# A change to a kernel

A Trainium2 kernel in Tile. Each change is traced through the code before it is run; then its result is given, and at the end why.

## The inputs

From the reference program:

~~~python
D_MODEL = 1024
BATCH = 1
SEQ = 256
DEPTH = 2
GRID_W = 64
Q_BLOCK = 128
HEAD_DIM = 64
ROPE_THETA = 10000.0
EPS = 1e-6
NEG_INF = -1e30
A_HEADS = 8
A_KV_HEADS = 2
B_HEADS = 8
B_BRANCHES = ((128, 1), (512, 4), (2048, 16))
NUM_BUCKETS = 32
REL_MAX_DISTANCE = 1024
C_HEADS = 16
C_Q_RANK = 256
C_KV_RANK = 128
C_NOPE_DIM = 64
C_ROPE_DIM = 32
C_V_DIM = 64
D_FF = 4 * D_MODEL
A_Q_W = A_HEADS * HEAD_DIM
A_KV_W = A_KV_HEADS * HEAD_DIM
B_W = B_HEADS * HEAD_DIM
AB_IN_W = A_Q_W + 2 * A_KV_W + 3 * B_W
AB_OUT_IN = A_Q_W + B_W
C_DOWN_W = C_Q_RANK + C_KV_RANK + C_ROPE_DIM
C_QK_DIM = C_NOPE_DIM + C_ROPE_DIM
C_OUT_IN = C_HEADS * C_V_DIM
N_EVEN = (DEPTH + 1) // 2
N_ODD = DEPTH // 2
kernel_name = "hybrid_gqa_dilated_mla_encoder"
_drawn_inputs = setup_inputs
def setup_inputs(seed: int = 0) -> dict:
    key = jax.random.key(seed)
    ks = jax.random.split(key, 20)
    f32 = jnp.float32
    def w(k, shape, fan_in):
        return jax.random.normal(k, shape, f32) * (fan_in ** -0.5)
    def g(k, shape):
        return 1.0 + 0.02 * jax.random.normal(k, shape, f32)
    return {
        "x": jax.random.normal(ks[0], (BATCH, SEQ, D_MODEL), f32),
        "norm_mix_g": g(ks[1], (DEPTH, D_MODEL)),
        "norm_mlp_g": g(ks[2], (DEPTH, D_MODEL)),
        "ab_w_in": w(ks[3], (N_EVEN, D_MODEL, AB_IN_W), D_MODEL),
        "a_q_norm_g": g(ks[4], (N_EVEN, HEAD_DIM)),
        "a_k_norm_g": g(ks[5], (N_EVEN, HEAD_DIM)),
        "ab_w_out": w(ks[6], (N_EVEN, AB_OUT_IN, D_MODEL), AB_OUT_IN),
        "rel_bias": 0.2 * jax.random.normal(ks[7], (NUM_BUCKETS, B_HEADS), f32),
        "c_w_down": w(ks[8], (N_ODD, D_MODEL, C_DOWN_W), D_MODEL),
        "c_q_norm_g": g(ks[9], (N_ODD, C_Q_RANK)),
        "c_kv_norm_g": g(ks[10], (N_ODD, C_KV_RANK)),
        "c_w_uq": w(ks[11], (N_ODD, C_Q_RANK, C_HEADS * C_QK_DIM), C_Q_RANK),
        "c_w_ukv": w(ks[12], (N_ODD, C_KV_RANK, C_HEADS * (C_NOPE_DIM + C_V_DIM)), C_KV_RANK),
        "c_w_out": w(ks[13], (N_ODD, C_OUT_IN, D_MODEL), C_OUT_IN),
        "mlp_w1": w(ks[14], (DEPTH, D_MODEL, D_FF), D_MODEL),
        "mlp_w2": w(ks[15], (DEPTH, D_FF, D_MODEL), D_FF),
        "final_norm_g": g(ks[16], (D_MODEL,)),
    }
def setup_inputs(seed=0):
    import zlib
    import numpy as np
    out = dict(_drawn_inputs(seed))
    spreads = {}
    factors = {'norm_mix_g': 7.994,
     'a_q_norm_g': 8.0,
     'a_k_norm_g': 8.0,
     'c_q_norm_g': 8.0,
     'c_kv_norm_g': 8.0,
     'final_norm_g': 2.841}
    for name, (base, spread) in spreads.items():
        noise = np.random.default_rng([zlib.crc32(name.encode()), seed]).standard_normal(out[name].shape)
        drawn = base * np.exp(spread * noise) if base else spread * noise
        out[name] = __import__('jax').numpy.asarray(drawn.astype(out[name].dtype))
    for name, factor in factors.items():
        out[name] = (out[name] * factor).astype(out[name].dtype)
    return out
~~~

## The kernel

This version passes the check below.

~~~python
import math
from contextlib import ExitStack
import numpy as np
import concourse.bass as bass
import concourse.tile as tile
from concourse import mybir
from concourse._compat import with_exitstack
F32 = mybir.dt.float32
F32R = mybir.dt.float32r
AF = mybir.ActivationFunctionType
OP = mybir.AluOpType
AX = mybir.AxisListType
PSUM = bass.MemoryType.PSUM
DRAM = bass.MemoryType.DRAM
P = 128
D = 1024
S = 256
NT = S // P
KT = D // P
GRID_W = 64
EPS = 1e-6
NEG = -1e30
HA = 8
HB = 8
HC = 16
DFF = 4096
CW = 2048
BRANCHES = ((128, 1), (512, 4), (2048, 16))
NUM_BUCKETS = 32
REL_MAX_DISTANCE = 1024
G_MIX, G_MLP, G_CQ, G_CKV = 0, 16, 32, 34
N_G = 35
R_AQ, R_AK, R_FIN = 0, 64, 128
N_R = 128 + D
K_COSA, K_SINA, K_CS, K_KR, K_ID, K_FLIP = 0, 128, 256, 512, 768, 896
N_K = 1024
def shape_constants():
    f = np.float32
    def inv_freq(dim):
        return np.power(f(10000.0), -np.arange(0, dim, 2, dtype=f) / f(dim), dtype=f)
    row = np.repeat(np.arange(S // GRID_W, dtype=f), GRID_W)
    col = np.tile(np.arange(GRID_W, dtype=f), S // GRID_W)
    ang = np.concatenate([row[:, None] * inv_freq(32)[None], col[:, None] * inv_freq(32)[None]], 1)
    cosa, sina = np.cos(ang, dtype=f), np.sin(ang, dtype=f)
    cosa = np.concatenate([cosa, cosa], 1)
    sina = np.concatenate([-sina, sina], 1)
    angc = np.arange(S, dtype=f)[:, None] * inv_freq(32)[None]
    cosc, sinc = np.cos(angc, dtype=f), np.sin(angc, dtype=f)
    cosc = np.concatenate([cosc, cosc], 1).T
    sinc = np.concatenate([-sinc, sinc], 1).T
    c = np.zeros((P, N_K), f)
    for t in range(NT):
        rows = slice(t * P, (t + 1) * P)
        c[:, K_COSA + 64 * t:K_COSA + 64 * t + 64] = cosa[rows]
        c[:, K_SINA + 64 * t:K_SINA + 64 * t + 64] = sina[rows]
    c[0:64, K_CS:K_CS + S] = 1.0
    c[64:96, K_CS:K_CS + S] = cosc
    c[96:128, K_CS:K_CS + S] = sinc
    c[:, K_KR:K_KR + S] = np.concatenate([sinc, sinc, cosc, cosc], 0)
    c[:, K_ID:K_ID + P] = np.eye(P, dtype=f)
    c[:, K_FLIP:K_FLIP + P] = np.eye(P, dtype=f)[::-1]
    d = np.arange(-(S - 1), S)
    nb = NUM_BUCKETS // 2
    exact = nb // 2
    n = np.abs(d)
    nf = np.maximum(n, 1).astype(f)
    large = exact + (np.log(nf / f(exact)) / f(math.log(REL_MAX_DISTANCE / exact))
                     * f(nb - exact)).astype(np.int32)
    bucket = np.where(d > 0, nb, 0) + np.where(n < exact, n, np.minimum(large, nb - 1))
    count = np.zeros(d.shape, np.int64)
    for w, dil in BRANCHES:
        count += (n % dil == 0) & (n <= (w // (2 * dil)) * dil)
    oh = np.zeros((NUM_BUCKETS + 1, 2 * S), f)
    oh[bucket, np.arange(len(d))] = 1.0
    oh[NUM_BUCKETS, :len(d)] = np.where(count > 0, np.log(np.maximum(count, 1)), NEG)
    oh[NUM_BUCKETS, len(d):] = NEG
    return c, oh
def weight_chunks():
    order = [("qA", 0), ("qA", 1), ("kvA", 0)]
    order += [("qkB", i) for i in range(4)] + [("vB", 0), ("vB", 1)]
    order += [("outA", i) for i in range(4)]
    for l in range(2):
        if l == 1:
            order += [("down", 0), ("down", 1), ("uq", 0), ("ukv", 0), ("uq", 1)]
            order += [("outC", i) for i in range(4)]
        for u in range(17):
            if u < 16:
                order.append((f"w1_{l}", u))
            if u > 0:
                order.append((f"w2_{l}", u - 1))
    return order
RAW_BUFS, W_BUFS, LEAD = 3, 8, 1
ORDER = weight_chunks()
N_CH = len(ORDER)
def pack_weights(ab_w_in, ab_w_out, c_w_down, c_w_uq, c_w_ukv, c_w_out, mlp_w1, mlp_w2):
    win, wout = ab_w_in[0], ab_w_out[0]
    def kmajor(w):
        r, c = w.shape
        return w.reshape(r // P, P, c).transpose(1, 0, 2).reshape(P, -1)
    perm = np.concatenate([np.arange(64) + 64 * h for j in range(4) for h in (j, j + 4)])
    qa = win[:, :512][:, perm]
    kva, qb, kb, vb = win[:, 512:768], win[:, 768:1280], win[:, 1280:1792], win[:, 1792:2304]
    wout = np.concatenate([wout[:512][perm], wout[512:]], 0)
    kr = c_w_down[0][:, 384:]
    krs = np.concatenate([kr[:, 16:], kr[:, :16]], 1)
    down = np.concatenate([c_w_down[0][:, :384], krs, krs, kr, kr], 1)
    uq = c_w_uq[0].reshape(256, HC, 96)
    uq = np.concatenate([uq, uq[:, :, 80:96], uq[:, :, 64:80]], 2).reshape(256, HC * 128)
    ukv = c_w_ukv[0].reshape(128, HC, 2, 64).transpose(0, 2, 1, 3).reshape(128, 2048)
    out = np.zeros((N_CH, P, CW), np.float32)
    for i, (name, j) in enumerate(ORDER):
        if name == "qA":
            a = kmajor(qa[512 * j:512 * j + 512])
        elif name == "kvA":
            a = kmajor(kva)
        elif name == "qkB":
            half, which = divmod(j, 2)
            a = kmajor((qb, kb)[which][:, 256 * half:256 * half + 256])
        elif name == "vB":
            a = kmajor(vb[512 * j:512 * j + 512])
        elif name in ("outA", "outC"):
            w = wout if name == "outA" else c_w_out[0]
            kh, c = divmod(j, 2)
            a = kmajor(w[512 * kh:512 * kh + 512, 512 * c:512 * c + 512])
        elif name == "down":
            a = kmajor(down[512 * j:512 * j + 512])
        elif name == "uq":
            a = kmajor(uq[:, 1024 * j:1024 * j + 1024])
        elif name == "ukv":
            a = ukv
        elif name.startswith("w1"):
            a = kmajor(mlp_w1[int(name[3])][:, 256 * j:256 * j + 256])
        else:
            a = kmajor(mlp_w2[int(name[3])][256 * j:256 * j + 256])
        out[i] = a
    return out
@with_exitstack
def encoder(ctx: ExitStack, tc: tile.TileContext, x, xt, wall, gcol, grow, const, onehot, relb, out):
    nc = tc.nc
    cp = ctx.enter_context(tc.tile_pool(name="cp", bufs=1))
    wp = ctx.enter_context(tc.tile_pool(name="wp", bufs=1))
    ap = ctx.enter_context(tc.tile_pool(name="ap", bufs=1))
    sp = ctx.enter_context(tc.tile_pool(name="sp", bufs=4))
    ps = ctx.enter_context(tc.tile_pool(name="ps", bufs=1, space=PSUM))
    dp = ctx.enter_context(tc.tile_pool(name="dp", bufs=1, space=DRAM))
    def psum(tag, bufs):
        return ps.tile([P, 512], F32, name=tag, tag=tag, bufs=bufs)
    def mm_bank():
        return psum("mm", 4)
    def s_bank():
        return psum("s", 2)
    def t_bank():
        return psum("pt", 1)
    def o_bank():
        return psum("o", 1)
    def small(n, bufs=4):
        return sp.tile([P, n], F32, name=f"sm{n}", tag=f"sm{n}", bufs=bufs)
    def work():
        return sp.tile([P, 512], F32, name="work", tag="work", bufs=6)
    def halves(z):
        return z.rearrange("p (m t) -> p m t", m=2)
    raws, parts, done = {}, {}, set()
    at = {"take": 0, "piece": 0, "quarter": 0}
    def load(i, pieces=1):
        if i >= N_CH:
            return
        raws[i] = wp.tile([P, CW], F32, name="raw", tag="raw", bufs=RAW_BUFS)
        for q in range(pieces):
            s = slice(q * CW // pieces, (q + 1) * CW // pieces)
            nc.sync.dma_start(raws[i][:, s], wall[i, :, s])
    def split_piece():
        i, q = divmod(at["piece"], 4)
        n = 2 if ORDER[i][0][0] == "w" and ORDER[i][1] > 0 else 1
        at["piece"] += n
        if q % 2 == 0:
            parts[i, q // 2] = [wp.tile([P, CW // 2], F32R, name=z, tag=z, bufs=W_BUFS) for z in ("whi", "wlo")]
        hi, lo = parts[i, q // 2]
        raw = raws[i][:, 512 * q:512 * (q + n)]
        s = slice(512 * (q % 2), 512 * (q % 2 + n))
        nc.scalar.copy(hi[:, s], raw)
        nc.vector.tensor_tensor(lo[:, s], raw, hi[:, s].bitcast(F32), op=OP.subtract)
        if q + n == 4:
            load(i + RAW_BUFS)
    def pump(n=2):
        for _ in range(n):
            p = at["piece"]
            if p >= 4 * N_CH or p >= at["quarter"] + LEAD:
                return
            if p % 4 == 0 and p // 4 >= 4 and p // 4 - 4 not in done:
                return
            split_piece()
    def quarter(n=2):
        at["quarter"] += 1
        pump(n)
    def take(name, j, n, whole=True):
        i = at["take"]
        assert ORDER[i] == (name, j), (ORDER[i], name, j)
        at["take"] += 1
        while whole and at["piece"] < 4 * i + 4:
            split_piece()
        def operand(k, c=slice(None)):
            half, kk = divmod(k, n // 2)
            return tuple(z.rearrange("p (k c) -> p k c", k=n // 2)[:, kk, c] for z in parts[i, half])
        return i, operand
    ALL = slice(None)
    def cols(i, n=P):
        return slice(i * n, i * n + n)
    def mm3(out, a, b, first, last):
        (ah, al), (bh, bl) = a, b
        nc.tensor.matmul(out, ah, bh, start=first, stop=False)
        nc.tensor.matmul(out, ah, bl, start=False, stop=False)
        nc.tensor.matmul(out, al, bh, start=False, stop=last)
    def pair(z, *idx):
        return z[0][idx], z[1][idx]
    def tok(z, k, t):
        return pair(z, ALL, k, cols(t))
    g = cp.tile([P, N_G], F32, name="g")
    nc.sync.dma_start(g, gcol)
    warm = small(1)
    nc.vector.memset(warm, 0.0)
    nc.scalar.activation(warm, warm, AF.Exp)
    xT = ap.tile([P, KT, S], F32, name="xT", tag="OT0")
    xt_v = xt.rearrange("(k p) t -> p k t", p=P)
    def load_x(a, b):
        nc.sync.dma_start(xT[:, a:b], xt_v[:, a:b])
    raws[0] = wp.tile([P, CW], F32, name="raw", tag="raw", bufs=RAW_BUFS)
    for a, b, q in ((0, 1, 0), (1, 2, 1), (2, 4, 2), (4, 8, 4)):
        load_x(a, b)
        for q in range(q, min(b, 4)):
            nc.sync.dma_start(raws[0][:, cols(q, 512)], wall[0, :, cols(q, 512)])
    load(1, 2)
    load(2)
    kc = cp.tile([P, N_K], F32, name="kc")
    xh = cp.tile([P, NT, D], F32, name="xh")
    nc.sync.dma_start(kc, const)
    ident, flip = kc[:, K_ID:K_ID + P], kc[:, K_FLIP:K_FLIP + P]
    junk = cp.tile([P, 512], F32, name="junk")
    mhalf = cp.tile([P, 16], F32, name="mhalf")
    nc.gpsimd.memset(mhalf, -0.5)
    ones = cp.tile([P, P], F32, name="ones")
    nc.gpsimd.memset(ones, 1.0)
    hT = [ap.tile([P, KT, S], F32R, name=f"hT{i}", tag=f"hT{i}") for i in range(2)]
    def rsqrt(u, n, dst):
        y, z = (small(16)[:, :n] for _ in range(2))
        if len(u.shape) == 3:
            y, z, dst = (v.rearrange("p (t h) -> p t h", t=u.shape[1]) for v in (y, z, dst))
            m = mhalf[:, :n].rearrange("p (t h) -> p t h", t=u.shape[1])
        else:
            m = mhalf[:, :n]
        nc.gpsimd.tensor_tensor(y, u, m, op=OP.pow)
        nc.gpsimd.tensor_tensor(z, y, y, op=OP.mult)
        nc.gpsimd.tensor_tensor(z, z, u, op=OP.mult)
        nc.gpsimd.tensor_scalar(z, z, -0.5, 1.5, op0=OP.mult, op1=OP.add)
        nc.gpsimd.tensor_tensor(dst, y, z, op=OP.mult)
    def mean_square(name):
        part, u = small(4), cp.tile([P, NT], F32, name=f"u{name}")
        for t in range(NT):
            for c in range(2):
                nc.scalar.activation(junk, xh[:, t, cols(c, 512)], AF.Square,
                                     accum_out=part[:, 2 * c + t:2 * c + t + 1])
        nc.gpsimd.tensor_tensor(u, part[:, 0:2], part[:, 2:4], op=OP.add)
        nc.gpsimd.tensor_scalar(u, u, 1.0 / D, EPS, op0=OP.mult, op1=OP.add)
        return u
    def row_scales(bank, which, columns):
        for t in range(NT):
            dg = sp.tile([P, P], F32, name="dg", tag="dg", bufs=2)
            nc.vector.tensor_scalar(dg, ident, columns(t), None, op0=OP.mult)
            nc.tensor.matmul(bank[:, which * S + t * P:which * S + t * P + P], ones, dg, start=True, stop=True)
    def attention(heads, fill, dst):
        n = len(heads)
        sb, prob, sums, pts = {}, {}, {}, {}
        def scores(h):
            if h < n:
                sb[h] = s_bank()
                heads[h]["scores"](sb[h])
        def maxima(h):
            if h < n:
                prob[h] = sp.tile([P, NT, S], F32, name="prob", tag="prob", bufs=3)
                sums[h] = small(2)
                heads[h]["max"](h, sb[h], prob[h])
        def exps(h):
            if h < n:
                heads[h]["exp"](h, sb.pop(h), prob[h], sums[h])
        def norm(h):
            if h < n:
                r = small(2)
                nc.vector.reciprocal(r, sums[h])
                for i in range(NT):
                    nc.vector.tensor_scalar(prob[h][:, i], prob[h][:, i], r[:, i:i + 1], None, op0=OP.mult)
        scores(0)
        fill(-1, 0)
        maxima(0)
        exps(0)
        scores(1)
        fill(-1, 1)
        norm(0)
        maxima(1)
        exps(1)
        def values(j):
            ob = o_bank()
            for c in range(NT):
                for s in range(2):
                    nc.tensor.matmul(ob[64 * s:64 * s + 64, :S], heads[2 * j + s]["v"](c), pts[2 * j + s][:, cols(c, S)],
                                     start=c == 0, stop=c == NT - 1)
            nc.scalar.copy(dst[0][:, j], ob[:, :S])
            nc.vector.tensor_tensor(dst[1][:, j], ob[:, :S], dst[0][:, j].bitcast(F32), op=OP.subtract)
        for h in range(n):
            flipped = heads[h]["flip"]
            pt = t_bank()
            for c in range(NT):
                for i in range(NT):
                    q = NT - 1 - i if flipped else i
                    nc.tensor.transpose(pt[:, c * S + q * P:c * S + q * P + P], prob[h][:, i, cols(c)],
                                        flip if flipped else ident)
            pts[h] = sp.tile([P, 512], F32, name="pts", tag="pts", bufs=3)
            nc.scalar.copy(pts[h], pt)
            scores(h + 2)
            norm(h + 1)
            fill(h, 0)
            if h % 2 == 0 and h > 0:
                values(h // 2 - 1)
            maxima(h + 2)
            fill(h, 1)
            exps(h + 2)
        fill(n, 0)
        values(n // 2 - 1)
    def scaled_softmax(scale, nscale):
        nb = {}
        def mx(h, sb, p):
            m, nb[h] = small(2), small(2)
            nc.vector.reduce_max(m, halves(sb), axis=AX.X)
            nc.vector.tensor_tensor(nb[h], m, nscale, op=OP.mult)
        def ex(h, sb, p, l):
            for i in range(NT):
                nc.scalar.activation(p[:, i], sb[:, cols(i, S)], AF.Exp, bias=nb[h][:, i:i + 1],
                                     scale=scale[:, i:i + 1], accum_out=l[:, i:i + 1])
        return {"max": mx, "exp": ex, "flip": False}
    def residual(acc, t, c, scale=None):
        dst = xh[:, t, cols(c, 512)]
        with tc.high_priority():
            if scale is None:
                nc.vector.tensor_tensor(dst, acc, dst, op=OP.add)
            else:
                nc.vector.scalar_tensor_tensor(dst, acc, scale, dst, op0=OP.mult, op1=OP.add)
    def turn(c, t, gbase):
        with tc.high_priority():
            pt = t_bank()
            for q in range(4):
                nc.tensor.transpose(pt[:, cols(q)], xh[:, t, cols(4 * c + q)], ident)
            ks = slice(4 * c, 4 * c + 4)
            gt = work()
            gv, pv = (z.rearrange("p (k t) -> p k t", k=4) for z in (gt, pt))
            nc.vector.tensor_tensor(gv, pv, g[:, gbase + 4 * c:gbase + 4 * c + 4][:, :, None].to_broadcast([P, 4, P]),
                                    op=OP.mult)
            hi, lo = hT[0][:, ks, cols(t)], hT[1][:, ks, cols(t)]
            nc.scalar.copy(hi, gv)
            nc.vector.tensor_tensor(lo, gv, hi.bitcast(F32), op=OP.subtract)
    class Later:
        todo = None
        def put(self, *a):
            self.todo = a
        def flush(self):
            if self.todo is not None:
                turn(*self.todo)
                self.todo = None
    later = Later()
    def out_first(name, src, acc):
        for c in range(2):
            i, w = take(name, c, 4)
            acc[c] = [mm_bank() for _ in range(NT)]
            for k in range(4):
                for t in range(NT):
                    mm3(acc[c][t], tok(src, k, t), w(k), k == 0, False)
                if k == 3:
                    done.add(i)
                quarter()
                yield
    def out_second(name, src, acc, gbase):
        for c in range(2):
            i, w = take(name, 2 + c, 4)
            for t in range(NT):
                for k in range(4):
                    mm3(acc[c][t], tok(src, 4 + k, t), w(k), False, k == 3)
                    if k == 1:
                        quarter()
                        later.flush()
                if t == 1:
                    done.add(i)
                residual(acc[c][t], t, c)
                later.put(c, t, gbase)
                quarter()
    def mlp(l, final, store):
        h2, down_w = {}, {}
        acc = {}
        with tc.tile_pool(name=f"mlp{l}", bufs=3) as mp:
            if final:
                grw = mp.tile([P, D], F32, name="grw", bufs=1)
                nc.gpsimd.dma_start(grw, bass.AP(tensor=grow.tensor, offset=grow.offset + R_FIN,
                                                 ap=[[0, P], [1, D]]))
            def activate(u, banks):
                r = work()
                w = 512 // len(banks)
                for i, b in enumerate(banks):
                    nc.scalar.activation(r[:, cols(i, w)], b[:, :w], AF.Relu)
                nc.vector.tensor_tensor(r, r, r, op=OP.mult)
                hi = mp.tile([P, 2, S], F32R, name="h2h", tag="h2h")
                lo = mp.tile([P, 2, S], F32R, name="h2l", tag="h2l")
                nc.scalar.copy(hi, halves(r))
                nc.vector.tensor_tensor(lo, halves(r), hi.bitcast(F32), op=OP.subtract)
                h2[u] = (hi, lo)
            def rows(out, w, m, ks):
                for k in ks:
                    mm3(out, w(k, cols(m)), pair(hT, ALL, k), k == 0, k == 7)
            def up(u):
                i, w = take(f"w1_{l}", u, 8)
                hb = s_bank()
                for m in range(2):
                    for ks in (range(4), range(4, 8)):
                        rows(hb[:, cols(m, S)], w, m, ks)
                        if m == 1 and ks[0] == 4:
                            done.add(i)
                            activate(u, [hb])
                        quarter()
            def down(u, c, t):
                i, w = down_w[u]
                for k in range(2):
                    mm3(acc[c, t], tok(h2[u], k, t), w(k, cols(c, 512)), u + k == 0,
                        k == 1 and u == (14 if final and c == 1 else 15))
            first = [take(f"w1_{l}", 0, 8)]
            hb = [[s_bank() for _ in range(2)], [mm_bank() for _ in range(2)]]
            for ks in (range(4), range(4, 8)):
                for u in range(2):
                    if len(first) < 2 and u == 1:
                        first.append(take(f"w1_{l}", 1, 8))
                    for m in range(2):
                        rows(hb[u][m][:, :S], first[u][1], m, ks)
                        if m == 1 and ks[0] == 4:
                            done.add(first[u][0])
                            activate(u, hb[u])
                        quarter()
                        later.flush()
            rs2 = cp.tile([P, NT], F32, name=f"rs2{l}")
            nc.vector.reciprocal(rs2, mean_square(f"m{l}"))
            for c in range(2):
                for t in range(NT):
                    acc[c, t] = mm_bank()
            for u in range(2, 16):
                down_w[u - 2] = take(f"w2_{l}", u - 2, 2)
                for c in range(2):
                    for t in range(NT):
                        down(u - 2, c, t)
                        if (c, t) == (1, 1):
                            done.add(down_w[u - 2][0])
                        quarter()
                up(u)
            for u in (14, 15):
                down_w[u] = take(f"w2_{l}", u, 2)
            groups = [(c, t) for c in range(2) for t in range(NT)]
            if not final:
                for c, t in groups:
                    down(14, c, t)
                    quarter()
                    later.flush()
                    down(15, c, t)
                    if (c, t) == (1, 1):
                        done.update(down_w[u][0] for u in (14, 15))
                    residual(acc[c, t], t, c, rs2[:, t:t + 1])
                    later.put(c, t, G_MIX + KT)
                    quarter()
                return
            for t in range(NT):
                y = mp.tile([P, D], F32, name="y", tag="y", bufs=2)
                sq = small(4)
                def add(acc_part, lo, hi, t=t):
                    dst = xh[:, t, lo:hi]
                    nc.vector.scalar_tensor_tensor(dst, acc_part, rs2[:, t:t + 1], dst, op0=OP.mult, op1=OP.add)
                def finish(q, lo, hi, t=t, y=y, sq=sq):
                    nc.scalar.activation(junk[:, :hi - lo], xh[:, t, lo:hi], AF.Square, accum_out=sq[:, q:q + 1])
                    nc.vector.tensor_tensor(y[:, lo:hi], xh[:, t, lo:hi], grw[:, lo:hi], op=OP.mult)
                down(14, 0, t)
                down(15, 0, t)
                add(acc[0, t], 0, 512)
                down(14, 1, t)
                finish(0, 0, 512)
                add(acc[1, t], 512, D)
                for q in range(2):
                    last = s_bank()
                    i, w = down_w[15]
                    lo = 512 + S * q
                    for k in range(2):
                        mm3(last[:, :S], tok(h2[15], k, t), w(k, slice(lo, lo + S)), k == 0, k == 1)
                    add(last[:, :S], lo, lo + S)
                    finish(1 + q, lo, lo + S)
                    if q == 0:
                        u0, u1 = small(1), small(1)
                        nc.vector.tensor_tensor(u0, sq[:, 0:1], sq[:, 1:2], op=OP.add)
                        nc.vector.tensor_scalar(u0, u0, 1.0 / D, EPS, op0=OP.mult, op1=OP.add)
                nc.vector.tensor_scalar(u1, sq[:, 2:3], 1.0 / D, u0, op0=OP.mult, op1=OP.add)
                rf = small(1)
                rsqrt(u1, 1, rf)
                nc.scalar.activation(y[:, :512], y[:, :512], AF.Copy, scale=rf)
                nc.vector.tensor_scalar(y[:, 512:], y[:, 512:], rf, None, op0=OP.mult)
                nc.scalar.dma_start(store[cols(t), :512], y[:, :512])
                nc.sync.dma_start(store[cols(t), 512:], y[:, 512:])
    with tc.tile_pool(name="l0", bufs=1) as lp:
        qA = [lp.tile([P, 4, S], F32R, name=f"qA{s}") for s in range(2)]
        kdA = lp.tile([P, 2, S], F32R, name="kdA")
        klA = lp.tile([P, S], F32R, name="klA")
        vA = lp.tile([P, NT, P], F32, name="vA")
        qB = [lp.tile([P, 4, S], F32R, name=f"qB{s}") for s in range(2)]
        kdB = lp.tile([P, HB, S], F32R, name="kdB")
        klB = lp.tile([P, 4, S], F32R, name="klB")
        vB = lp.tile([P, NT, 512], F32, name="vB")
        tab = lp.tile([P, 4, NT, 64], F32, name="tab")
        rs_b = lp.tile([P, S], F32, name="rs_b")
        fq = lp.tile([P, HA, NT], F32, name="fq")
        nfq = lp.tile([P, HA, NT], F32, name="nfq")
        rs0 = lp.tile([P, NT], F32, name="rs0")
        rq0 = lp.tile([P, NT], F32, name="rq0")
        gaq = lp.tile([P, P], F32, name="gaq")
        rb = lp.tile([NUM_BUCKETS + 1, HB], F32, name="rb")
        OT = [ap.tile([P, KT, S], F32R, name=f"OT{i}", tag=f"OT{i}") for i in range(2)]
        nc.gpsimd.dma_start(gaq, bass.AP(tensor=grow.tensor, offset=grow.offset, ap=[[0, P], [1, P]]))
        oh = sp.tile([P, 512], F32, name="oh", tag="prob", bufs=3)
        nc.gpsimd.dma_start(oh[:NUM_BUCKETS + 1, :], onehot)
        nc.vector.memset(rb, 1.0)
        nc.gpsimd.dma_start(rb[:NUM_BUCKETS, :], relb)
        acc = [mm_bank() for _ in range(NT)]
        with tc.manual_schedule():
            for j in range(2):
                i, w = take("qA", j, 4, whole=False)
                for k in range(4):
                    kk = 4 * j + k
                    gc = g[:, G_MIX + kk:G_MIX + kk + 1]
                    nc.scalar.activation(hT[0][:, kk], xT[:, kk], AF.Copy, scale=gc)
                    nc.vector.scalar_tensor_tensor(hT[1][:, kk], xT[:, kk], gc, hT[0][:, kk].bitcast(F32),
                                                   op0=OP.mult, op1=OP.subtract)
                    split_piece()
                    for t in range(NT):
                        mm3(acc[t], tok(hT, kk, t), w(k), kk == 0, kk == 7)
                    at["quarter"] += 1
                done.add(i)
                if j == 0:
                    nc.sync.dma_start(xh, x.rearrange("(t p) d -> p t d", p=P))
            lines = o_bank()
            nc.tensor.matmul(lines[:HB, :], rb, oh[:NUM_BUCKETS + 1, :], start=True, stop=True)
            line_d = dp.tile([HB, 2 * S], F32, name="line_d")
            ls = sp.tile([P, 512], F32, name="ls", tag="pts", bufs=3)
            nc.scalar.copy(ls[:HB, :], lines[:HB, :])
            nc.gpsimd.dma_start(line_d, ls[:HB, :])
        i, w = take("kvA", 0, 8)
        acckv = [mm_bank() for _ in range(NT)]
        for q in range(4):
            for k in (2 * q, 2 * q + 1):
                for t in range(NT):
                    mm3(acckv[t][:, :S], tok(hT, k, t), w(k), k == 0, k == 7)
            if q == 3:
                done.add(i)
            quarter()
        bias = {}
        def load_bias(j):
            bias[j] = lp.tile([P, 2, 3 * P], F32, name="bias", tag="bias", bufs=2)
            nc.gpsimd.dma_start(bias[j], bass.AP(tensor=line_d.tensor, offset=line_d.offset + 4 * S * j,
                                                 ap=[[1, P], [2 * S, 2], [1, 3 * P]]))
        def rope_a(a, src, heads, i, t):
            b = work()
            v = src.rearrange("p (h e) -> p h e", e=64)
            av, bv = (z[:, :64 * heads].rearrange("p (h e) -> p h e", e=64) for z in (a, b))
            cs, sn = tab[:, i, t], tab[:, i + 1, t]
            nc.vector.tensor_tensor(av, v, cs[:, None, :].to_broadcast([P, heads, 64]), op=OP.mult)
            nc.vector.tensor_tensor(bv[:, :, 0:32], v[:, :, 32:64],
                                    sn[:, None, 0:32].to_broadcast([P, heads, 32]), op=OP.mult)
            nc.vector.tensor_tensor(bv[:, :, 32:64], v[:, :, 0:32],
                                    sn[:, None, 32:64].to_broadcast([P, heads, 32]), op=OP.mult)
            nc.vector.tensor_tensor(a, a, b[:, :64 * heads], op=OP.add)
        def stack(dst, src, col):
            for s in range(2):
                own, other = cols(s, 64), cols(1 - s, 64)
                nc.scalar.copy(dst[s][own, col[0], col[1]], src[own])
                nc.vector.tensor_tensor(dst[s][other, col[0], col[1]], src[own],
                                        dst[s][own, col[0], col[1]].bitcast(F32), op=OP.subtract)
        def mixer_a():
            sums = sp.tile([P, NT, 10], F32, name="sums", tag="sums", bufs=1)
            for t in range(NT):
                sq, sk = work(), work()
                nc.scalar.activation(sq, acc[t], AF.Square)
                nc.scalar.activation(sk[:, :P], acckv[t][:, :P], AF.Square)
                nc.vector.reduce_sum(sums[:, t, 0:8], sq.rearrange("p (h e) -> p h e", e=64), axis=AX.X)
                nc.vector.reduce_sum(sums[:, t, 8:10], sk[:, :P].rearrange("p (h e) -> p h e", e=64), axis=AX.X)
                yield
            for r, (gi, t) in enumerate((a, b) for a in range(2) for b in range(NT)):
                cs, sn = kc[:, K_COSA + 64 * t:K_COSA + 64 * t + 64], kc[:, K_SINA + 64 * t:K_SINA + 64 * t + 64]
                gv = gaq[:, cols(gi, 64)]
                nc.gpsimd.tensor_tensor(tab[:, 2 * gi, t], cs, gv, op=OP.mult)
                nc.gpsimd.tensor_tensor(tab[:, 2 * gi + 1, t, 0:32], sn[:, 0:32], gv[:, 32:64], op=OP.mult)
                nc.gpsimd.tensor_tensor(tab[:, 2 * gi + 1, t, 32:64], sn[:, 32:64], gv[:, 0:32], op=OP.mult)
            u0 = mean_square("a")
            eu = small(2)
            nc.gpsimd.tensor_scalar(eu, u0, EPS, None, op0=OP.mult)
            rsqrt(u0, NT, rs0)
            nc.gpsimd.tensor_scalar(rq0, rs0, 0.125, None, op0=OP.mult)
            rk, f = small(4), sp.tile([P, NT, 8], F32, name="fa", tag="fa", bufs=1)
            for t in range(NT):
                nc.gpsimd.tensor_scalar(sums[:, t], sums[:, t], 1.0 / 64, eu[:, t:t + 1], op0=OP.mult, op1=OP.add)
            rsqrt(sums[:, :, 8:10], 4, rk)
            yield
            for t in range(NT):
                rsqrt(sums[:, t, 0:8], 8, f[:, t])
            nc.gpsimd.tensor_scalar(fq, f.rearrange("p t h -> p h t"), 0.125, None, op0=OP.mult)
            nc.gpsimd.tensor_scalar(nfq, f.rearrange("p t h -> p h t"), -0.125, None, op0=OP.mult)
            yield
            kr = sp.tile([P, NT, P], F32, name="kr", tag="pts", bufs=3)
            for t in range(NT):
                qr = sp.tile([P, 512], F32, name="qr", tag="prob", bufs=3)
                rope_a(qr, acc[t], HA, 0, t)
                pt = t_bank()
                for j in range(4):
                    nc.tensor.transpose(pt[:, cols(j)], qr[:, cols(j)], ident)
                stack(qA, pt.rearrange("p (j q) -> p j q", j=4), (ALL, cols(t)))
                yield
            for t in range(NT):
                rope_a(kr[:, t], acckv[t][:, :P], 2, 2, t)
                for gq in range(2):
                    nc.vector.tensor_scalar(kr[:, t, cols(gq, 64)], kr[:, t, cols(gq, 64)],
                                            rk[:, 2 * t + gq:2 * t + gq + 1], None, op0=OP.mult)
                nc.scalar.activation(vA[:, t], acckv[t][:, P:2 * P], AF.Copy, scale=rs0[:, t:t + 1])
            pk = o_bank()
            for t in range(NT):
                nc.tensor.transpose(pk[:, cols(t)], kr[:, t], ident)
            for s in range(2):
                own, other = cols(s, 64), cols(1 - s, 64)
                nc.scalar.copy(kdA[own, s], pk[own, :S])
                nc.scalar.copy(kdA[other, s], pk[own, :S])
                nc.vector.tensor_tensor(klA[own], pk[own, :S], kdA[own, s].bitcast(F32), op=OP.subtract)
            yield
            rsp = o_bank()
            row_scales(rsp, 0, lambda t: rs0[:, t:t + 1])
            nc.scalar.copy(rs_b, rsp[:, :S])
        def qk_b(half, bank):
            i, w = take("qkB", 2 * half, 8)
            pb = bank()
            q = work()
            for t in range(NT):
                for z in range(2):
                    for k in range(4 * z, 4 * z + 4):
                        mm3(pb[:, cols(t, S)], tok(hT, k, t), w(k), k == 0, k == 7)
                    if t + z == 2:
                        done.add(i)
                    quarter()
                    yield
            i, w = take("qkB", 2 * half + 1, 8)
            kb = bank()
            for m in range(2):
                for z in range(2):
                    for k in range(4 * z, 4 * z + 4):
                        mm3(kb[:, cols(m, S)], w(k, cols(m)), pair(hT, ALL, k), k == 0, k == 7)
                    if m + z == 2:
                        done.add(i)
                    if m == 1 and z == 0:
                        for t in range(NT):
                            nc.scalar.activation(q[:, cols(t, S)], pb[:, cols(t, S)], AF.Copy, scale=rq0[:, t:t + 1])
                    quarter()
                    yield
            pt = bank()
            for m in range(2):
                for t in range(NT):
                    nc.tensor.transpose(pt[:, m * S + t * P:m * S + t * P + P],
                                        q[:, t * S + m * P:t * S + m * P + P], flip)
            two = slice(2 * half, 2 * half + 2)
            stack(qB, halves(pt), (two, ALL))
            kf = work()
            nc.vector.tensor_tensor(halves(kf), halves(kb), rs_b[:, None, :].to_broadcast([P, 2, S]), op=OP.mult)
            for s in range(2):
                own, other = cols(s, 64), cols(1 - s, 64)
                hs = slice(4 * half + s, 4 * half + s + 3, 2)
                nc.scalar.copy(kdB[own, hs], halves(kf[own]))
                nc.scalar.copy(kdB[other, hs], halves(kf[own]))
                nc.vector.tensor_tensor(klB[own, two], halves(kf[own]), kdB[own, hs].bitcast(F32), op=OP.subtract)
            yield
        def v_b():
            va = [mm_bank() for _ in range(NT)]
            for j in range(2):
                i, w = take("vB", j, 4)
                for k in range(4):
                    for t in range(NT):
                        mm3(va[t], tok(hT, 4 * j + k, t), w(k), j + k == 0, j * 4 + k == 7)
                    if k == 3:
                        done.add(i)
                    quarter()
                    yield
            for t in range(NT):
                nc.scalar.activation(vB[:, t], va[t], AF.Copy, scale=rs0[:, t:t + 1])
            yield
        side = mixer_a()
        for _ in qk_b(0, s_bank):
            next(side, None)
        for _ in side:
            pass
        def scores_two(q, kd, kl, s, j, order):
            own = cols(s, 64)
            def f(sb):
                for i in range(NT):
                    o = sb[:, cols(i, S)]
                    nc.tensor.matmul(o, q[s][:, j, cols(order[i])], kd, start=True, stop=False)
                    nc.tensor.matmul(o, q[s][own, j, cols(order[i])], kl, start=False, stop=True)
            return f
        def head_a(h):
            j, s = divmod(h, 2)
            return {"scores": scores_two(qA, kdA[:, s], klA[cols(s, 64)], s, j, (0, 1)),
                    "v": lambda c: vA[:, c, cols(s, 64)],
                    **scaled_softmax(fq[:, 2 * j + s], nfq[:, 2 * j + s])}
        def head_b(h):
            j, s = divmod(h, 2)
            nb = {}
            def mx(n, sb, p):
                m, nb[0] = small(2), small(2)
                for i in range(NT):
                    nc.vector.tensor_tensor_reduce(
                        out=p[:, i], in0=sb[:, cols(i, S)], in1=bias[j][:, s, i * P:i * P + S],
                        op0=OP.add, op1=OP.max, scale=1.0, scalar=-3.0e38, accum_out=m[:, i:i + 1])
                nc.vector.tensor_scalar(nb[0], m, -1.0, None, op0=OP.mult)
                if s == 1 and j < 2:
                    load_bias(j + 2)
            def ex(n, sb, p, l):
                for i in range(NT):
                    nc.scalar.activation(p[:, i], p[:, i], AF.Exp, bias=nb[0][:, i:i + 1],
                                         accum_out=l[:, i:i + 1])
            return {"scores": scores_two(qB, kdB[:, h], klB[cols(s, 64), j], s, j, (1, 0)), "max": mx, "exp": ex,
                    "v": lambda c: vB[:, c, cols(h, 64)], "flip": True}
        oacc = {}
        for j in range(2):
            load_bias(j)
        def filler():
            yield from qk_b(1, mm_bank)
            yield from v_b()
            yield "second"
            yield from out_first("outA", OT, oacc)
        fl = filler()
        phase = [0]
        def fill(h, part):
            if phase[0] == 0:
                n = 1 if h < 7 else 100
            else:
                n = 1 if part == 0 or h >= 14 else 0
            if h < 0:
                n = 1
            for _ in range(n):
                r = next(fl, None)
                if r == "second":
                    phase[0] = 1
                    return
                if r is None and n == 100:
                    return
        attention([head_a(h) for h in range(HA)] + [head_b(h) for h in range(HB)], fill, OT)
        for _ in fl:
            pass
    out_second("outA", OT, oacc, G_MLP)
    mlp(0, False, None)
    with tc.tile_pool(name="l1", bufs=1) as lp:
        cqT = [lp.tile([P, 2, S], F32R, name=f"cqT{i}") for i in range(2)]
        ckT = [lp.tile([P, S], F32R, name=f"ckT{i}") for i in range(2)]
        qT = lp.tile([P, HC, S], F32, name="qT")
        kT = lp.tile([P, HC, S], F32, name="kT")
        vC = lp.tile([P, NT, D], F32, name="vC")
        kra = lp.tile([P, S], F32, name="kra")
        both = lp.tile([P, 2 * NT], F32, name="both")
        sc, nsc = both[:, :NT], both[:, NT:]
        OT = [ap.tile([P, KT, S], F32R, name=f"OT{i}", tag=f"OT{i}") for i in range(2)]
        M_CK, M_CQ0, M_CQ1, M_KR = 2, 0, 1, 3
        pd = {M_CK: s_bank(), M_CQ0: s_bank(), M_CQ1: mm_bank(), M_KR: mm_bank()}
        order = (M_CK, M_CQ0, M_CQ1, M_KR)
        sqs = sp.tile([P, 2, S], F32, name="sqs", tag="prob", bufs=3)
        ckg = sp.tile([P, 2, S], F32, name="ckg", tag="prob", bufs=3)
        def after_down(m):
            v = pd[m][:, :S]
            if m == M_KR:
                nc.scalar.copy(kra, v)
            elif m == M_CK:
                nc.scalar.activation(ckg[:, 0], v, AF.Copy, scale=g[:, G_CKV:G_CKV + 1])
                nc.scalar.activation(ckg[:, 1], v, AF.Square)
            else:
                gc = g[:, G_CQ + m:G_CQ + m + 1]
                nc.scalar.activation(cqT[0][:, m], v, AF.Copy, scale=gc)
                nc.vector.scalar_tensor_tensor(cqT[1][:, m], v, gc, cqT[0][:, m].bitcast(F32),
                                               op0=OP.mult, op1=OP.subtract)
                nc.scalar.activation(sqs[:, m], v, AF.Square)
        for j in range(2):
            i, w = take("down", j, 4)
            for n, m in enumerate(order):
                for k in range(4):
                    kk = 4 * j + k
                    mm3(pd[m][:, :S], w(k, cols(m)), pair(hT, ALL, kk), kk == 0, kk == 7)
                if n == 3:
                    done.add(i)
                if j == 1:
                    after_down(m)
                quarter()
                later.flush()
        def latent():
            u1 = mean_square("c")
            yield
            pm = o_bank()
            for t in range(NT):
                nc.tensor.matmul(pm[:, t:t + 1], ckg[:, 1, cols(t)], ones[:, 0:1], start=True, stop=True)
                for k in range(2):
                    nc.tensor.matmul(pm[:, 2 + t:3 + t], sqs[:, k, cols(t)], ones[:, 0:1], start=k == 0, stop=k == 1)
            uu, eu, f = small(6), small(2), small(6)
            nc.gpsimd.tensor_scalar(eu, u1, EPS, None, op0=OP.mult)
            nc.vector.scalar_tensor_tensor(uu[:, 0:2], pm[:, 0:2], 1.0 / 128, eu, op0=OP.mult, op1=OP.add)
            nc.vector.scalar_tensor_tensor(uu[:, 2:4], pm[:, 2:4], 1.0 / 256, eu, op0=OP.mult, op1=OP.add)
            nc.gpsimd.tensor_copy(uu[:, 4:6], u1)
            rsqrt(uu, 6, f)
            yield
            nc.gpsimd.tensor_scalar(sc, f[:, 2:4], 96.0 ** -0.5, None, op0=OP.mult)
            nc.gpsimd.tensor_scalar(nsc, f[:, 2:4], -(96.0 ** -0.5), None, op0=OP.mult)
            pr = t_bank()
            row_scales(pr, 0, lambda t: f[:, t:t + 1])
            ckf = work()
            nc.vector.tensor_tensor(ckf[:, :S], ckg[:, 0], pr[:, :S], op=OP.mult)
            nc.scalar.copy(ckT[0], ckf[:, :S])
            nc.vector.tensor_tensor(ckT[1], ckf[:, :S], ckT[0].bitcast(F32), op=OP.subtract)
            yield
            row_scales(pr, 1, lambda t: f[:, 4 + t:5 + t])
            tr, krb = work(), work()
            nc.vector.tensor_tensor(tr[:, :S], kc[:, K_KR:K_KR + S], pr[:, S:], op=OP.mult)
            nc.vector.tensor_tensor(krb[64:128, :S], kra[0:64], tr[0:64, :S], op=OP.mult)
            nc.vector.tensor_tensor(kra[64:128], kra[64:128], tr[64:128, :S], op=OP.mult)
            nc.vector.tensor_tensor(kra[64:128], kra[64:128], krb[64:128, :S], op=OP.add)
            yield
        def q_up(j):
            i, w = take("uq", j, 2)
            for hp in range(4):
                pb = mm_bank()
                for m in range(2):
                    for k in range(2):
                        mm3(pb[:, cols(m, S)], w(k, cols(2 * hp + m)), pair(cqT, ALL, k), k == 0, k == 1)
                if hp == 3:
                    done.add(i)
                quarter()
                h = 8 * j + 2 * hp
                nc.vector.tensor_tensor(qT[:, h:h + 2], halves(pb),
                                        kc[:, None, K_CS:K_CS + S].to_broadcast([P, 2, S]), op=OP.mult)
                yield
        side = latent()
        for _ in q_up(0):
            next(side, None)
        for _ in side:
            pass
        iv, wv = take("ukv", 0, 2)
        def k_up(q):
            pb = mm_bank()
            for m in range(2):
                mm3(pb[:, cols(m, S)], wv(0, cols(2 * q + m)), ckT, True, True)
            nc.vector.tensor_copy(kT[64:128, 4 * q:4 * q + 4],
                                  kra[64:128][:, None, :].to_broadcast([64, 4, S]))
            pv = halves(pb)
            nc.scalar.copy(kT[0:64, 4 * q:4 * q + 3:2], pv[0:64])
            nc.scalar.copy(kT[0:64, 4 * q + 1:4 * q + 4:2], pv[64:128])
        k_up(0)
        quarter(1)
        for c in range(2):
            for t in range(NT):
                pb = mm_bank()
                mm3(pb, pair(ckT, ALL, cols(t)), wv(1, cols(c, 512)), True, True)
                nc.scalar.copy(vC[:, t, cols(c, 512)], pb)
            quarter(1)
        oacc = {}
        def filler():
            up = q_up(1)
            k_up(1)
            yield
            k_up(2)
            yield
            next(up)
            yield
            k_up(3)
            done.add(iv)
            quarter()
            yield
            for _ in up:
                yield
            yield "second"
            yield from out_first("outC", OT, oacc)
        fl = filler()
        phase = [0]
        def fill(h, part):
            if h < 0 or part == 1:
                n = 0
            else:
                n = 1 if phase[0] == 0 or h >= 8 else 0
            for _ in range(n):
                if next(fl, None) == "second":
                    phase[0] = 1
        def head_c(h):
            def scores(sb):
                for i in range(NT):
                    nc.tensor.matmul(sb[:, cols(i, S)], qT[:, h, cols(i)], kT[:, h], start=True, stop=True)
            return {"scores": scores, "v": lambda c: vC[:, c, cols(h, 64)], **soft}
        soft = scaled_softmax(sc, nsc)
        attention([head_c(h) for h in range(HC)], fill, OT)
        for _ in fl:
            pass
    out_second("outC", OT, oacc, G_MLP + KT)
    mlp(1, True, out)
def kernel(x, norm_mix_g, norm_mlp_g, ab_w_in, a_q_norm_g, a_k_norm_g, ab_w_out, rel_bias, c_w_down,
           c_q_norm_g, c_kv_norm_g, c_w_uq, c_w_ukv, c_w_out, mlp_w1, mlp_w2, final_norm_g):
    import concourse.bacc as bacc
    from concourse.bass_utils import run_bass_kernel_spmd
    a = {k: np.asarray(v) for k, v in locals().items() if k not in ("bacc", "run_bass_kernel_spmd")}
    const, onehot = shape_constants()
    def column(v):
        return v.reshape(-1, P).T
    arrays = {
        "x": np.ascontiguousarray(a["x"][0]),
        "xt": np.ascontiguousarray(a["x"][0].T),
        "wall": pack_weights(a["ab_w_in"], a["ab_w_out"], a["c_w_down"], a["c_w_uq"], a["c_w_ukv"],
                             a["c_w_out"], a["mlp_w1"], a["mlp_w2"]),
        "gcol": np.ascontiguousarray(np.concatenate(
            [column(a["norm_mix_g"]), column(a["norm_mlp_g"]), column(a["c_q_norm_g"]),
             column(a["c_kv_norm_g"])], 1)),
        "grow": np.concatenate([a["a_q_norm_g"][0], a["a_k_norm_g"][0], a["final_norm_g"]])[None],
        "const": const,
        "onehot": onehot,
        "relb": np.ascontiguousarray(a["rel_bias"]),
    }
    nc = bacc.Bacc("TRN2", target_bir_lowering=False, num_devices=1)
    args = [nc.dram_tensor(f"in_{k}", v.shape, mybir.dt.from_np(v.dtype), kind="ExternalInput").ap()
            for k, v in arrays.items()]
    out = nc.dram_tensor("out_0", (S, D), F32, kind="ExternalOutput").ap()
    with tile.TileContext(nc) as tc:
        encoder(tc, *args, out)
    r = run_bass_kernel_spmd(nc, [{f"in_{k}": v for k, v in arrays.items()}], core_ids=[0])
    return r.results[0]["out_0"].reshape(1, S, D)
~~~

## The check

Each version is built for the chip and then run in the instruction-level simulator with its race detector on. The run must end, and the outputs must be finite and agree with the reference within bounds. A version can fail by a data race, a semaphore race, a deadlock, NaN or inf, wrong values, a read of memory that it has not written, or a refusal by the build. The simulator fills memory that was never written with NaN and refuses most reads of bytes that still belong to an earlier tile. Tile gives a tile its slot at its first write; tiles of one tag take their slots in the order in which the code first writes them, while other ready work may be reordered; a deadlock over slots is found when the kernel is built.

## Change 1, to the kernel above

~~~diff
--- before.py
+++ after.py
@@ -89,7 +89,7 @@
             if u > 0:
                 order.append((f"w2_{l}", u - 1))
     return order
-RAW_BUFS, W_BUFS, LEAD = 3, 8, 1
+RAW_BUFS, W_BUFS, LEAD, EARLY = 3, 8, 2, 2
 ORDER = weight_chunks()
 N_CH = len(ORDER)
 def pack_weights(ab_w_in, ab_w_out, c_w_down, c_w_uq, c_w_ukv, c_w_out, mlp_w1, mlp_w2):
@@ -477,12 +477,12 @@
                 def finish(q, lo, hi, t=t, y=y, sq=sq):
                     nc.scalar.activation(junk[:, :hi - lo], xh[:, t, lo:hi], AF.Square, accum_out=sq[:, q:q + 1])
                     nc.vector.tensor_tensor(y[:, lo:hi], xh[:, t, lo:hi], grw[:, lo:hi], op=OP.mult)
+                down(14, 1, t)
+                add(acc[1, t], 512, D)
                 down(14, 0, t)
                 down(15, 0, t)
                 add(acc[0, t], 0, 512)
-                down(14, 1, t)
                 finish(0, 0, 512)
-                add(acc[1, t], 512, D)
                 for q in range(2):
                     last = s_bank()
                     i, w = down_w[15]
@@ -603,13 +603,13 @@
             for t in range(NT):
                 nc.gpsimd.tensor_scalar(sums[:, t], sums[:, t], 1.0 / 64, eu[:, t:t + 1], op0=OP.mult, op1=OP.add)
             rsqrt(sums[:, :, 8:10], 4, rk)
+            keys.append(rk)
             yield
             for t in range(NT):
                 rsqrt(sums[:, t, 0:8], 8, f[:, t])
             nc.gpsimd.tensor_scalar(fq, f.rearrange("p t h -> p h t"), 0.125, None, op0=OP.mult)
             nc.gpsimd.tensor_scalar(nfq, f.rearrange("p t h -> p h t"), -0.125, None, op0=OP.mult)
             yield
-            kr = sp.tile([P, NT, P], F32, name="kr", tag="pts", bufs=3)
             for t in range(NT):
                 qr = sp.tile([P, 512], F32, name="qr", tag="prob", bufs=3)
                 rope_a(qr, acc[t], HA, 0, t)
@@ -618,6 +618,12 @@
                     nc.tensor.transpose(pt[:, cols(j)], qr[:, cols(j)], ident)
                 stack(qA, pt.rearrange("p (j q) -> p j q", j=4), (ALL, cols(t)))
                 yield
+            rsp = o_bank()
+            row_scales(rsp, 0, lambda t: rs0[:, t:t + 1])
+            nc.scalar.copy(rs_b, rsp[:, :S])
+            yield
+        def mixer_a_keys(rk):
+            kr = sp.tile([P, NT, P], F32, name="kr", tag="pts", bufs=3)
             for t in range(NT):
                 rope_a(kr[:, t], acckv[t][:, :P], 2, 2, t)
                 for gq in range(2):
@@ -633,9 +639,6 @@
                 nc.scalar.copy(kdA[other, s], pk[own, :S])
                 nc.vector.tensor_tensor(klA[own], pk[own, :S], kdA[own, s].bitcast(F32), op=OP.subtract)
             yield
-            rsp = o_bank()
-            row_scales(rsp, 0, lambda t: rs0[:, t:t + 1])
-            nc.scalar.copy(rs_b, rsp[:, :S])
         def qk_b(half, bank):
             i, w = take("qkB", 2 * half, 8)
             pb = bank()
@@ -691,11 +694,6 @@
             for t in range(NT):
                 nc.scalar.activation(vB[:, t], va[t], AF.Copy, scale=rs0[:, t:t + 1])
             yield
-        side = mixer_a()
-        for _ in qk_b(0, s_bank):
-            next(side, None)
-        for _ in side:
-            pass
         def scores_two(q, kd, kl, s, j, order):
             own = cols(s, 64)
             def f(sb):
@@ -751,6 +749,16 @@
                     return
                 if r is None and n == 100:
                     return
+        keys = []
+        side = mixer_a()
+        for _ in qk_b(0, s_bank):
+            next(side, None)
+        for _ in range(EARLY):
+            next(fl)
+        for _ in side:
+            pass
+        for _ in mixer_a_keys(keys[0]):
+            pass
         attention([head_a(h) for h in range(HA)] + [head_b(h) for h in range(HB)], fill, OT)
         for _ in fl:
             pass
~~~

### Trace

1. Hunks, in order.
 - Constants: `LEAD` 1 to 2, new `EARLY` = 2; touches how far `pump` splits weights ahead (tags raw, whi, wlo).
 - Final `mlp`: `down(14, 1, t)` and `add(acc[1, t], 512, D)` move ahead of the c=0 work.
 - `mixer_a`: `keys.append(rk)`; `rsp`/`rs_b` placed before a new yield; the key part (`kr`, `pk`, `vA`, `kdA`, `klA`) becomes `mixer_a_keys(rk)`.
 - The block driving `qk_b(0)` moves below `fill`, with `EARLY` steps of `fl` before the keys. Tags mm, o, pts and work are involved.

2. Does `LEAD = 2` make a split wait for a slot held by later code? A chunk uses two halves, so 8 slots per tag hold four chunks. `pump` stops on `p // 4 - 4 not in done` at each chunk start. First trips: after the manual block piece = 8 and quarter = 8; `take("kvA")` brings piece to 12. Limits are then 11, 12, 13, 14, so pieces 12 and 13 (chunk 3) are split early, into the fourth pair of slots, never used before. Next, `take("qkB", 0)` finishes chunk 3 at piece 16; chunk 4 needs chunk 0, which is done.

3. Middle trip: `ukv` stays live until `done.add(iv)`. Chunks iv+1 to iv+3 fit beside it, and iv+4 is held by the guard. Last trip: `p >= 4 * N_CH` returns. With n = 2 the pieces go 0, 2, so a chunk start is never skipped. `raws[i]` is created by `load(i + RAW_BUFS)` when chunk i-3 is fully split, which precedes any split of i. The larger lead reads nothing unloaded.

4. Final `mlp`. `down` stops at `u == (14 if final and c == 1 else 15)`, so `acc[1, t]` is complete after `down(14, 1, t)`, whose start flag is false since u + k > 0. `acc[0, t]` lies in another mm bank, so neither clears the other's bits. The missing u = 15, c = 1 product comes through `last`, with `k == 0` as start, and is added afterwards to the same half of `xh`. `finish(0, 0, 512)` still follows `add(acc[0, t], 0, 512)`. The sum order in the upper half is unchanged.

5. Is `rs_b` written before `qk_b(0)` reads it? `qk_b` yields 4 + 4 + 1 = 9 times. `mixer_a` now yields twice for sums, then rk, fq, qr 0, qr 1, and rsp: seven. `rs_b` is written in the 7th `next(side)`, while `kf` is written after the 8th. The read of `rq0` lies in segment 7, after six calls; `rq0` is written in the third.

6. Does the early `pb` starve on mm? All four banks hold `acc[0]`, `acc[1]`, `acckv[0]`, `acckv[1]`. By the 8th call `mixer_a` has ended, and its last `acc` reads, `rope_a(qr, acc[t], HA, 0, t)`, ran in calls 5 and 6. So two banks come free from earlier code, and `pb` takes one. Two `next(fl)` calls cover only t = 0 with z = 0 and 1; `kb` is not written yet. `acckv` stays in its banks until `mixer_a_keys` reads it. Had more than two mm tiles been written there, the wait would be on later code; only one is. In `pb`, the t = 1 group's start clears the bank's bits only after the t = 0 group is finished, and the PSUM page of the Trainium skill says this clears bits and leaves data.

7. Other tags. o has one buffer: `lines`, `rsp`, `pk` in turn, each read (`nc.scalar.copy(rs_b, rsp[:, :S])`) before the next write. `kr` takes a pts slot after `ls`, before `pts[0]`. `rk` is an sm4 tile and no `small(4)` follows before its use. The early `q = work()` is first written at step 7, so it holds no slot meanwhile.

8. Names: `keys = []` precedes the first `next(side, None)`, and `fl = filler()` precedes the moved block. `keys[0]` is appended in the third call. `tab` rows 2 and 3 and `rs0`, which the keys read, are also written by then.

9. `load_bias(0)` and `(1)` now precede the mixer. They read `line_d`, written in the manual block. Largest index in a line: 127 + 383 = 510, inside 512. Two bias slots hold both.

10. Fill count: 2 early, 2 at h = -1, 14 for h = 0 to 6, total 18 = 9 + 9. At h = 7 part 0 the next item is "second", so `phase` flips at that h and `out_first` again begins at h = 8, when `OT` column 0 exists. Second-half `qB` is ready at step 9, before head 12's scores. `assert ORDER[i]` holds: takes run 3, 4, 5, 6 in order.

11. Weighing: no fault was found. The riskiest access is early `pb` in mm, closed by `rope_a(qr, acc[t], HA, 0, t)` lying wholly before it. The forecast is that the version passes.

Verdict before the run: it passes the check (chance of passing: 92 in 100).

### Result

The version passed the check.

## Why change 1 passed

A near version read memory that it had not written, or went out of bounds:

~~~text
RuntimeError: Attempt to read data for sbuf tensor rs_b_116 (id: 30) accessed memory that's uninitialized
~~~

From that version to this one:

~~~diff
--- before.py
+++ after.py
@@ -619,4 +619,8 @@
                 stack(qA, pt.rearrange("p (j q) -> p j q", j=4), (ALL, cols(t)))
                 yield
+            rsp = o_bank()
+            row_scales(rsp, 0, lambda t: rs0[:, t:t + 1])
+            nc.scalar.copy(rs_b, rsp[:, :S])
+            yield
         def mixer_a_keys(rk):
             kr = sp.tile([P, NT, P], F32, name="kr", tag="pts", bufs=3)
@@ -636,7 +640,4 @@
                 nc.vector.tensor_tensor(klA[own], pk[own, :S], kdA[own, s].bitcast(F32), op=OP.subtract)
             yield
-            rsp = o_bank()
-            row_scales(rsp, 0, lambda t: rs0[:, t:t + 1])
-            nc.scalar.copy(rs_b, rsp[:, :S])
         def qk_b(half, bank):
             i, w = take("qkB", 2 * half, 8)
~~~

The change could most easily have broken at `rs_b`. `qk_b(0)` reads it in `nc.vector.tensor_tensor(halves(kf), halves(kb), rs_b[:, None, :]...`, the ninth segment, which runs after eight `next(side, None)` calls. `mixer_a` now has seven yields: two for sums, then rk, fq, two qr turns, and the new one. The seventh call therefore runs `nc.scalar.copy(rs_b, rsp[:, :S])`, two segments before the read.

The near version kept that copy at the end of `mixer_a_keys`. The new driver runs that generator only after the whole `for _ in qk_b(0, s_bank)` loop, so the multiply came first in code order and nothing had written `rs_b`. The message names that tensor and says uninitialized; it does not name the reader, but `kf` in `qk_b(0)` is the likely one. The versions differ only in where these three lines stand and in one added yield.

In the passing kernel before the change, the copy stood in `mixer_a` after its seventh yield and ran in the eighth call, just before the read.

The deciding rule comes from the code's call order and the message: memory must be written before it is read. On a chip the near version would likely use whatever bytes lay there; not run.

The trace in hindsight. Step 5 decided it: its counts of nine and seven hold, and it places the `rs_b` write before the `kf` read. Step 11 ranks the early `pb` as riskier, yet the near run broke at `rs_b`; step 5 had already closed that place. The recounts agree: split limits 11 to 14, fill total 18 = 9 + 9, largest line index 510, two mm banks free with one taken. The result settles, for the build and simulator, the open points of slots for `pb`, `kr` and `rk` and the larger `LEAD`; it settles nothing about the chip.

To carry over. When a generator that is stepped against another is cut in two, count the yields again and check that every tile the other one reads, here `rs_b`, is still written in a part that runs before that read.
